# A change to a kernel

A Trainium2 kernel in Tile. Each change is traced through the code before it is run; then its result is given, and at the end why.

## The inputs

From the reference program:

~~~python
D_MODEL = 1024
BATCH = 1
SEQ = 1024
DEPTH = 1
GRID_W = 64
CTX_LEN = 256
EPS = 1e-6
CONV_W = 4
N_BRANCH = 3
S5_WIDTH = D_MODEL // 2
S5_GROUP = 16
S5_GROUPS = S5_WIDTH // S5_GROUP
S5_STATE = 64
M2_HEAD_DIM = 64
M2_INNER = D_MODEL
M2_HEADS = M2_INNER // M2_HEAD_DIM
M2_GROUPS = 4
M2_HPG = M2_HEADS // M2_GROUPS
M2_STATE = 64
M2_CHUNK = 128
M2_CONV_DIM = M2_INNER + 2 * M2_GROUPS * M2_STATE
LRU_WIDTH = D_MODEL // 2
LRU_BLOCKS = 8
LRU_BLOCK = LRU_WIDTH // LRU_BLOCKS
LRU_C = 8.0
N_EXPERTS = 16
CAPACITY = 2
D_EXPERT = D_MODEL
D_IN = S5_WIDTH + M2_INNER + M2_CONV_DIM + 2 * M2_HEADS + 2 * LRU_WIDTH + N_BRANCH * D_MODEL
kernel_name = 'hybrid_s5_ssd_rglru_ecmoe_diffusion'
~~~

The reference program's inputs, by name, type and shape:

~~~text
x: float32 [1, 1024, 1024]
c: float32 [1, 1024]
ctx: float32 [1, 256, 1024]
c_ctx: float32 [1024]
w_mod: float32 [1, 1024, 6144]
b_mod: float32 [1, 6144]
norm1_g: float32 [1, 1024]
norm2_g: float32 [1, 1024]
w_in: float32 [1, 1024, 7200]
s5_lam_re: float32 [1, 2, 32, 64]
s5_lam_im: float32 [1, 2, 32, 64]
s5_log_step: float32 [1, 2, 32]
s5_b_re: float32 [1, 2, 32, 64, 16]
s5_b_im: float32 [1, 2, 32, 64, 16]
s5_c_re: float32 [1, 2, 32, 16, 64]
s5_c_im: float32 [1, 2, 32, 16, 64]
s5_d: float32 [1, 512]
s5_w_glu: float32 [1, 512, 2048]
m2_conv_w: float32 [1, 4, 1536]
m2_conv_b: float32 [1, 1536]
m2_dt_bias: float32 [1, 2, 16]
m2_a_log: float32 [1, 2, 16]
m2_d: float32 [1, 16]
m2_norm_g: float32 [1, 1024]
m2_w_out: float32 [1, 1024, 1024]
lru_conv_w: float32 [1, 4, 512]
lru_conv_b: float32 [1, 512]
lru_w_a: float32 [1, 2, 8, 64, 64]
lru_b_a: float32 [1, 2, 512]
lru_w_x: float32 [1, 2, 8, 64, 64]
lru_b_x: float32 [1, 2, 512]
lru_lam: float32 [1, 2, 512]
lru_w_out: float32 [1, 512, 1024]
w_o: float32 [1, 1024, 1024]
moe_w_router: float32 [1, 1024, 16]
moe_w1: float32 [1, 16, 1024, 1024]
moe_w3: float32 [1, 16, 1024, 1024]
moe_w2: float32 [1, 16, 1024, 1024]
final_norm_g: float32 [1024]
~~~

## The kernel

This version passes the check below. Parts that the changes do not touch are left out, as marked.

~~~python
import math
from contextlib import ExitStack
import concourse.bass as bass
import concourse.tile as tile
from concourse import mybir
from concourse._compat import with_exitstack
F32 = mybir.dt.float32
F32R = mybir.dt.float32r
U32 = mybir.dt.uint32
I32 = mybir.dt.int32
AF = mybir.ActivationFunctionType
ALU = mybir.AluOpType
# ... lines 13 to 15 left out
P = 128
D = 1024
KC = 8
S = 1024
SC = 256
ST = S + SC
EPS = 1e-6
WPRI = 1500
T5B = 7
LHI, LLO = 80.0, -300.0
FMIN = 1.2e-38
NTASK = (3, 3, 2, 3, 3, 3, 3, 2)
NEP = 4
NHI = 4
NMG = 2
GD = (3, 4)
H4 = (1, 5, 10)
RW4 = 2
PCH = 600
FB = 1
HXP = (1, 4, 7)
HXC = (0, 2, 4, 6)
NER = 8
FJ = 2
# ... lines 40 to 48 stand in the diff
EXT = ("ysm", "fg", "ysm", "fg")
GRP = ((2, 2), (2,), (2,))
S5B = {"Pm": 1, "Gt": 2, "co": 1, "si": 1, "rho": 1, "M": 2}
TWO_PI = 2.0 * math.pi
INV_2PI = 1.0 / TWO_PI
MAGIC = 1.5 * 2.0 ** 23
RC1 = 6.28125
RC2 = TWO_PI - RC1
OFF_U, OFF_Z, OFF_XBC, OFF_DT, OFF_XL, OFF_GL, OFF_G = 0, 512, 1536, 3072, 3104, 3616, 4128
def dap(t, off, dims):
    return bass.AP(tensor=t.tensor, offset=t.offset + off, ap=[list(d) for d in dims])
@with_exitstack
def backbone(ctx: ExitStack, tc: tile.TileContext, I, out, dbg=None, stop=None):
    nc = tc.nc
    V, A, G, T, Y = nc.vector, nc.scalar, nc.gpsimd, nc.tensor, nc.sync
    def emit(name, t, dt=F32):
        if dbg is None:
            return
        shape = tuple(t.shape)
        o = nc.dram_tensor("dbg_" + name, shape, dt, kind="ExternalOutput").ap()
        Y.dma_start(o, t)
        dbg.append("dbg_" + name)
    cp = ctx.enter_context(tc.tile_pool(name="const", bufs=1))
    dr = ctx.enter_context(tc.tile_pool(name="dram", bufs=1, space=DRAM))
    wstack = ctx.enter_context(ExitStack())
    wp = wstack.enter_context(tc.tile_pool(name="wp", bufs=2, reuse_waits="tile"))
# ... lines 75 to 81 left out
    ident = cp.tile([P, P], F32, name="ident")
    jp = cp.tile([P, P], F32, name="jp")
    G.iota(jp, pattern=[[1, P]], base=0, channel_multiplier=-1, allow_small_or_imprecise_dtypes=True)
    V.tensor_scalar(ident, jp, 0.0, None, op0=ALU.is_equal)
    mle = cp.tile([P, P], F32, name="mle")
    V.tensor_scalar(mle, jp, 0.0, None, op0=ALU.is_ge)
    mge = cp.tile([P, P], F32, name="mge")
    V.tensor_scalar(mge, jp, 0.0, None, op0=ALU.is_le)
    ones = cp.tile([P, P], F32, name="ones")
    V.memset(ones, 1.0)
    mhalf = cp.tile([P, 1], F32, name="mhalf")
    V.memset(mhalf, -0.5)
    pcols = cp.tile([P, P], F32, name="pcols")
    ccols = cp.tile([P, 64], F32, name="ccols")
    scc = cp.tile([P, KC, 2], F32, name="scc")
    dt = cp.tile([P, 320], F32, name="dt")
    dtb = cp.tile([P, 1], F32, name="dtb")
    PC = {}
    def pc(nm, k):
        return pcols[:, PC[nm] + k:PC[nm] + k + 1]
    def rstd_of(ssq, v, n=1):
        a, c = v[:, 0:n], v[:, n:2 * n]
        V.tensor_scalar(a, ssq, 1.0 / D, EPS, op0=ALU.mult, op1=ALU.add)
# ... lines 105 to 108 left out
            raw = wp.tile([P, nk, m], F32, tag="raw", name="raw_" + nm, bufs=3)
# ... lines 110 to 132 left out
        A.activation(jk, xt, AF.Square, accum_out=ss[:, i:i + 1])
        v = p0x.tile([P, 2], F32, tag="v", name=f"v{i}", bufs=10)
        V.tensor_scalar(xt, xt, rstd_of(ss[:, i:i + 1], v), None, op0=ALU.mult)
    with tc.high_priority(offset=20000):
        with tc.tile_pool(name="p0", bufs=1, reuse_waits="tile") as p0:
# ... lines 138 to 141 left out
            for nm, src, n in (("b_mod", I["b_mod"], 48), ("n1g", I["norm1_g"], 8), ("m2g", I["m2_norm_g"], 8),
                               ("m2cb", I["m2_conv_b"], 12), ("lcb", I["lru_conv_b"], 4),
                               ("lba", I["lru_b_a"], 8), ("lbx", I["lru_b_x"], 8), ("llam", I["lru_lam"], 8)):
                small.append((prow[at:at + n, :], dap(src, 0, [[P, n], [1, P]])))
                PC[nm] = at
                at += n
            small += [(crow[0:48, :], dap(I["m2_conv_w"], 0, [[P, 48], [1, P]])), (crow[48:64, :], dap(I["lru_conv_w"], 0, [[P, 16], [1, P]]))]
            for i in range(8):
                x_load(i)
                for _ in range(2):
# ... lines 152 to 165 left out
            for i in range(8):
                x_norm(i)
                for h in range(2):
                    tb = bank(f"xtb{i}_{h}")
# ... lines 170 to 177 left out
            V.tensor_copy(pcols, pb[:, 0:P])
# ... lines 179 to 188 left out
            for n in range(4):
                V.tensor_add(modT[:, 4 * n:4 * n + 4, :], pmt[:, 0:392].rearrange("p (b r) -> p b r", r=98)[:, :, 32 * n:32 * n + 2],
                             pcols[:, PC["b_mod"] + 4 * n:PC["b_mod"] + 4 * n + 4][:, :, None].to_broadcast([P, 4, 2]))
            V.tensor_scalar(gs, modT[:, 8:16, :], 1.0, None, op0=ALU.add)
            V.tensor_mul(gs, gs, pcols[:, PC["n1g"]:PC["n1g"] + 8][:, :, None].to_broadcast([P, 8, 2]))
# ... lines 194 to 201 left out
        def modulate(k, e, src, t, hh, ll, E):
            A.activation(hh, src, AF.Identity, bias=modT[:, k, e:e + 1], scale=gs[:, k, e:e + 1])
            V.tensor_scalar(t, src, gs[:, k, e:e + 1], modT[:, k, e:e + 1], op0=ALU.mult, op1=ALU.add)
# ... lines 205 to 226 left out
        dv = dt.rearrange("p (c e) -> p c e", c=10)
        for h in range(2):
            T.transpose(pd[:, h * P:(h + 1) * P], dtT[:, h * P:(h + 1) * P], ident)
            V.tensor_copy(dv[:, h:8:2], pd[:, h * P:(h + 1) * P].rearrange("p (j e) -> p j e", j=4))
        T.transpose(pd[:, 256:320], dtT[0:64, 256:384], ident[:64, :64])
        V.tensor_copy(dv[:, 8:10], pd[:, 256:320].rearrange("p (j e) -> p j e", j=2))
    p0x.release()
    if dbg is not None:
        [(emit(f"hx{k}", hxh[k].bitcast(F32)), emit(f"hxl{k}", hxl[k].bitcast(F32))) for k in range(KC)]
    if stop == "h":
        cstack.close(); hstack.close()
        return
    def mm3(ps, wh, wl, xh, xl, nk, first=True, last=True):
        for k in range(nk):
            T.matmul(ps, wh(k), xh(k), start=(first and k == 0), stop=False)
            T.matmul(ps, wh(k), xl(k), start=False, stop=False)
            T.matmul(ps, wl(k), xh(k), start=False, stop=(last and k == nk - 1))
    def proj_chunk(w, m, nm, evac, c):
        t0, n, xh, xl, s0 = ((0, 512, hxh, hxl, 0), (512, 512, hxh, hxl, 512), (1024, 256, hch, hcl, 0))[c]
        ps = pbank(f"pj_{nm}_{t0}")
        mm3(ps[:m, :n], lambda k: w[0][:, k, :], lambda k: w[1][:, k, :], lambda k: xh[k][:, s0:s0 + n], lambda k: xl[k][:, s0:s0 + n], KC)
        with tc.high_priority(offset=WPRI):
            evac(ps, t0, n)
    def proj(col, m, joint, nm, evac):
# ... lines 251 to 256 stand in the diff
    xbcd = [dr.tile([P, 2, S], F32, name=f"xbcd{t}") for t in range(4)]
    bcd = [dr.tile([P, 2, S], F32, name=f"bcd{t}") for t in range(4)]
    xed = dr.tile([10, P, 4, 512], F32, name="xed")
    btd = dr.tile([10, P, 256], F32, name="btd")
    szd = [dr.tile([P, 2, S], F32, name=f"szd{t}") for t in range(4)]
    with tc.tile_pool(name="p1", bufs=1, reuse_waits="tile") as p1:
        NT = 19
        lam = p1.tile([P, 2, 32], F32, name="lam")
        pl = bank("pl")
        for e, nm in enumerate(("s5_lam_re", "s5_lam_im")):
            ln = p1.tile([32, 2, 64], F32, tag="ln", name=f"ln{e}", bufs=2)
            Y.dma_start(ln, dap(I[nm], 0, [[64, 32], [2048, 2], [1, 64]]))
            T.transpose(pl[:, e * 32:(e + 1) * 32], ln.rearrange("g d p -> g (d p)"), ident[:32, :32])
        V.tensor_copy(lam, pl[:, 0:64].rearrange("p (e g) -> p e g", e=2))
        step = p1.tile([P, 32], F32, name="step")
        for d in range(2):
            Y.dma_start(step[64 * d:64 * d + 64, :], dap(I["s5_log_step"], 32 * d, [[0, 64], [1, 32]]))
        A.activation(step, step, AF.Exp)
        arai = p1.tile([P, 2, 32], F32, name="arai")
        V.tensor_mul(arai, lam, step[:, None, :].to_broadcast([P, 2, 32]))
        a8 = p1.tile([P, 2, 32], F32, name="a8")
        V.tensor_scalar(a8, arai, 8.0, None, op0=ALU.mult)
        nA = p1.tile([P, NT], F32, name="nA")
# ... lines 280 to 287 left out
        nJ = p1.tile([P, 160], F32, name="nJ")
# ... lines 289 to 292 left out
        r8 = p1.tile([P, 32], F32, name="r8")
        A.activation(r8, a8[:, 0], AF.Exp)
        mca = p1.tile([P, 32, 32], F32, name="mca")
        V.tensor_mul(mca, a8[:, 0, :, None].to_broadcast([P, 32, 32]), nJ[:, None, 0:32].to_broadcast([P, 32, 32]))
        A.activation(mca, mca, AF.Exp)
        pidx = p1.tile([64, 4], F32, name="pidx")
        G.iota(pidx[:, 0:1], pattern=[[1, 1]], base=0, channel_multiplier=1, allow_small_or_imprecise_dtypes=True)
        par = p1.tile([64, 2], F32, name="par")
        for q, b in enumerate((16.0, 32.0, 48.0)):
# ... lines 302 to 304 left out
        V.tensor_scalar(par[:, 0:1], par[:, 1:2], -1.0, 1.0, op0=ALU.mult, op1=ALU.add)
        eye16 = p1.tile([64, 16], F32, name="eye16")
        V.reduce_sum(eye16, ident[0:64, 0:64].rearrange("p (g o) -> p o g", o=16), axis=AX.X)
        d16 = p1.tile([64, 8], F32, name="d16")
        Y.dma_start(d16, dap(I["s5_d"], 0, [[1, 64], [64, 8]]))
        def sincos(ang, tmp, co, si):
            V.tensor_scalar(tmp, ang, INV_2PI, MAGIC, op0=ALU.mult, op1=ALU.add)
            V.tensor_scalar(tmp, tmp, MAGIC, None, op0=ALU.subtract)
            V.scalar_tensor_tensor(ang, tmp, -RC1, ang, op0=ALU.mult, op1=ALU.add)
            V.scalar_tensor_tensor(ang, tmp, -RC2, ang, op0=ALU.mult, op1=ALU.add)
            V.tensor_scalar(ang, ang, -math.pi, math.pi, op0=ALU.max, op1=ALU.min)
            A.activation(si, ang, AF.Sin)
            A.activation(tmp, ang, AF.Sin, scale=0.5)
            A.activation(tmp, tmp, AF.Square)
            V.tensor_scalar(co, tmp, -2.0, 1.0, op0=ALU.mult, op1=ALU.add)
        pw = p1.tile([P, 2, 32, NT], F32, name="pw")
        if True:
            shp = [P, 32, NT]
            q5 = lambda nm, n: p1.tile([P, 640], F32, tag="tt", name=nm, bufs=4)[:, 0:n]
            q4 = lambda nm, n: p1.tile([P, 512], F32, tag="td", name=nm, bufs=5)[:, 0:n]
# ... lines 325 to 330 left out
            A.activation(mag, mag, AF.Exp)
# ... lines 332 to 340 left out
            V.reciprocal(den[:, 0], den[:, 0])
# ... lines 342 to 350 left out
            cB = p1.tile([P, 3, 32, 16], F32, name="cB")
            Bn = [q4(f"Bn{e}", 512).rearrange("p (g i) -> p g i", i=16) for e in range(2)]
            for e, nm in enumerate(("s5_b_re", "s5_b_im")):
# ... lines 354 to 365 left out
            Cn = p1.tile([P, 2, 512], F32, name="Cn")
            for e, nm in enumerate(("s5_c_re", "s5_c_im")):
                cb_ = bank(f"cb{e}")
                for b in range(4):
                    ct_ = p1.tile([P, 2, 64], F32, tag="ln", name=f"cld{e}{b}", bufs=2)
# ... lines 371 to 376 left out
        def u_proj(*cts):
            us = [p1.tile([P, 8, 160], F32, tag="ac", name=f"ush{c}", bufs=2) for c in cts]
# ... lines 379 to 395 left out
        def s5_tab(hb):
            ctile, half = divmod(hb, 2)
            g0 = 4 * hb
            gsl = slice(g0, g0 + 4)
            t5 = lambda nm, n=640: p1.tile([P, n], F32, tag="tt", name=f"{nm}{hb}", bufs=4)
# ... lines 401 to 403 left out
            co = p1.tile(sh3, F32, tag="co", name=f"co{hb}", bufs=S5B["co"])
            si = p1.tile(sh3, F32, tag="si", name=f"si{hb}", bufs=S5B["si"])
# ... lines 406 to 410 left out
            rho = p1.tile([P, 4, P], F32, tag="rho", name=f"rho{hb}", bufs=S5B["rho"])
# ... lines 412 to 428 left out
            Pm = p1.tile([P, 2, 4, P], F32, tag="Pm", name=f"Pm{hb}", bufs=S5B["Pm"])
            for e in range(2):
                tb = bank(f"ptb{hb}_{e}")
# ... lines 432 to 439 left out
            Gt = p1.tile([P, 2, 4, 144], F32, tag="Gt", name=f"Gt{hb}", bufs=S5B["Gt"])
# ... lines 441 to 448 left out
            kf = bank(f"kf{hb}")
            kb = bank(f"kb{hb}")
# ... lines 451 to 458 left out
            rsb = p1.tile([64, 240], F32, tag="rsb", name=f"rsb{hb}", bufs=2)
            for e in range(2):
                for o, src in ((slice(0, 112), kb[0:64, e * 144 + 32:e * 144 + 144]), (slice(112, 240), kf[0:64, e * 128:e * 128 + 128]),
# ... lines 462 to 464 left out
                    else:
                        V.scalar_tensor_tensor(rsb[:, o], src, par[:, e:e + 1], rsb[:, o], op0=ALU.mult, op1=ALU.add)
            V.scalar_tensor_tensor(rsb[:, 112:128], eye16, d16[:, hb:hb + 1], rsb[:, 112:128], op0=ALU.mult, op1=ALU.add)
            Y.dma_start(rd[hb], rsb)
            M = p1.tile([P, 4, P], F32, tag="M", name=f"M{hb}", bufs=S5B["M"])
            for g in range(4):
                Y.dma_start(M[:, g, :], dap(rd[hb], g * 3840, [[16, 8], [240, 16], [1, P]]))
            st5[hb] = (co, si, rho, Pm, Gt, M)
        def s5_dat(hb):
            ctile, half = divmod(hb, 2)
            t5 = lambda nm, n=512: p1.tile([P, n], F32, tag="td", name=f"{nm}{hb}", bufs=5)
            co, si, rho, Pm, Gt, M = st5.pop(hb)
            U = p1.tile([P, 641], F32, tag="U", name=f"U{hb}", bufs=2)
            G.memset(U[:, 640:641], 0.0)
            Y.dma_start(U[:, 0:640], ud[hb])
            cx = psp.tile([P, 512], F32, tag="pm", name=f"cx{hb}", bufs=1).rearrange("p (e g c) -> p e g c", e=4, g=4)
# ... lines 481 to 483 left out
            fin = p1.tile([P, 2, 4], F32, tag="fin", name=f"fin{hb}", bufs=2)
            ta = p1.tile([P, 2, 4, 32], F32, tag="ta", name=f"ta{hb}", bufs=1)
# ... lines 486 to 495 left out
            for e in range(2):
                vp = bank(f"vp{hb}_{e}").rearrange("p (g c) -> p g c", g=4)
# ... lines 498 to 512 left out
            for e in range(2):
# ... lines 514 to 516 left out
                V.tensor_tensor_scan(w[0:64, :], rf[0:64, :], w[0:64, :], 0.0, op0=ALU.mult, op1=ALU.add)
                V.tensor_tensor_scan(w[64:128, ::-1], rf[64:128, ::-1], w[64:128, ::-1], 0.0, op0=ALU.mult, op1=ALU.add)
# ... lines 519 to 525 left out
            yp = bank(f"yp{hb}").rearrange("p (g c) -> p g c", g=4)
# ... lines 527 to 530 left out
            ys = p1.tile([P, 4, P], F32, tag="td", name=f"ys{hb}", bufs=5)
            A.activation(ys, yp, AF.Gelu_apprx_tanh)
            Y.dma_start(yd[hb], ys)
            for g in range(4):
                Y.dma_start(s5_dram[ctile][64 * half + 16 * g:64 * half + 16 * g + 16, :].rearrange("o (t c) -> o t c", t=8),
                            dap(yd[hb], g * P, [[512, 16], [16 * 512, 8], [1, P]]))
        def conv_proj(col, wcol, bias, nm, func, dst, tok=None):
            xp = p1.tile([P, 1286], F32, tag="xp", name="xp_" + nm, bufs=2)
# ... lines 539 to 545 left out
            ac = p1.tile([P, 1283], F32, tag="ac", name="ac_" + nm, bufs=2)
            A.activation(ac, xp[:, 0:1283], AF.Identity, bias=bias, scale=wcol(0))
            for k in range(1, 4):
                V.scalar_tensor_tensor(ac, xp[:, k:k + 1283], wcol(k), ac, op0=ALU.mult, op1=ALU.add)
# ... lines 550 to 557 left out
            for (c0, n) in ((8, 2), (0, 4), (4, 4)):
                tb = bank(f"xtb_{nm}{c0}")
                for q in range(n):
                    o = (c0 + q) * P if c0 < 8 else 1027 + q * P
                    T.transpose(tb[:, q * P:(q + 1) * P], ac[:, o:o + P], ident)
                ts_ = p1.tile([P, 512], F32, tag="td", name=f"ts_{nm}{c0}", bufs=5)
                A.copy(ts_[:, 0:n * P], tb[:, 0:n * P])
                if tok < 8:
                    o = dap(xed, c0 * P * 2048 + (tok // 2) * 512 + (tok % 2) * P, [[2048, P], [P * 2048, n], [1, P]])
                else:
                    o = dap(btd, c0 * P * 256 + (tok - 8) * P, [[256, P], [P * 256, n], [1, P]])
                Y.dma_start(o, ts_[:, 0:n * P].rearrange("p (c e) -> p c e", c=n))
        def xl_task(t):
            conv_proj(OFF_XL + t * P, lambda k: ccols[:, 48 + 4 * k + t:49 + 4 * k + t], pc("lcb", t), f"xl{t}", None, lambda ac: Y.dma_start(xcd[t], ac))
        def gl_task(t):
            def ev(ps, t0, n):
                gt = p1.tile([P, 512], F32, tag="td", name=f"gt{t}_{t0}", bufs=5)
                A.activation(gt, ps, AF.Gelu_apprx_tanh)
                Y.dma_start(gld[t][:, t0:t0 + n], gt)
            proj(OFF_GL + t * P, P, False, f"gl{t}", ev)
        def xb_store(t, ac):
            if t < 8:
                Y.dma_start(xbcd[t // 2][:, t % 2, :], ac[:, 0:S])
                return
            for gg in range(2):
                for cpy in range(2):
# ... lines 584 to 589 stand in the diff
        s5_tab(0)
        u_proj(0, 1)
        for hb in range(8):
# ... lines 593 to 598 stand in the diff
            t()
# ... lines 600 to 619 stand in the diff
    rowsd = dr.tile([4, 8, 2, 4, P], F32, name="rowsd")
    rbd = dr.tile([1, S], F32, name="rbd")
    gtd = [[dr.tile([P, S], F32, name=f"gtd{b}{d}") for d in range(KC)] for b in range(3)]
    zp = hstack.enter_context(tc.tile_pool(name="zp", bufs=1, reuse_waits="tile"))
    psstack.close()
    ps2 = tc.alloc_tile_pool(name="ps2", bufs=1, space=PSUM, reuse_waits="tile")
    pb2 = lambda tag, nm: ps2.tile([P, 512], F32, tag=tag, name=nm, bufs=2)
    with tc.tile_pool(name="p2", bufs=1, reuse_waits="tile") as p2, tc.manual_schedule(engines=MEN3):
        steps = [(w, c, k) for w in range(32) for c in range(2) for k in range(KC)]
        todo = {}
        raws, ws, pps = {}, {}, {}
        def plan(at, f, *args):
            todo.setdefault(max(int(at), 0), []).append((f, args))
        def w_load(w):
            col = OFF_Z + w * P if w < 8 else OFF_G + (w - 8) * P
            raws[w] = wp.tile([P, KC, P], F32, tag="raw", name=f"raw_zg{w}", bufs=3)
            Y.dma_start(raws[w], dap(I["w_in"], col, [[7200, P], [P * 7200, KC], [1, P]]))
        def w_hi(w):
            ws[w] = [wp.tile([P, KC, P], F32R, tag=t, name=f"{t}_zg{w}", bufs=2) for t in ("whi", "wlo")]
            A.copy(ws[w][0], raws[w])
        def w_lo(w):
            V.tensor_sub(ws[w][1], raws.pop(w), ws[w][0].bitcast(F32))
        zts = {}
        def z_tanh(w, c):
            zts[w, c] = zp.tile([P, 512], F32, tag="zt", name=f"zt{w}{c}", bufs=3)
            A.activation(zts[w, c], pps[w, c], AF.Tanh, scale=0.5)
            if w >= 8:
                Y.dma_start(gtd[(w - 8) // KC][(w - 8) % KC][:, c * 512:(c + 1) * 512], zts[w, c])
        def z_mul(w, c):
            zt = zts[w, c]
            V.scalar_tensor_tensor(zt, zt, 1.0, pps[w, c], op0=ALU.add, op1=ALU.mult)
            Y.dma_start(szd[w // 2][:, w % 2, c * 512:(c + 1) * 512], zt)
        for w in range(32):
            plan(16 * w - 40, w_load, w)
            plan(16 * w - 13, w_hi, w)
            plan(16 * w - 10, w_lo, w)
            for c in range(2):
                plan(16 * w + 8 * c + 9, z_tanh, w, c)
                if w < 8:
                    plan(16 * w + 8 * c + 11, z_mul, w, c)
        n3 = [P, 10, 2, 16]
        dtv = dt.rearrange("p (c d h) -> p c d h", c=10, d=2)
        arow = p2.tile([P, 32], F32, name="arow")
        Y.dma_start(arow, dap(I["m2_a_log"], 0, [[0, P], [1, 32]]))
        la, XA, XL, At, dtd = (p2.tile(n3, F32, name=n) for n in ("la", "XA", "XL", "At", "dtd"))
        lim = p2.tile([P, 2, P], F32, name="lim")
        decS = p2.tile([P, 10, 16], F32, name="decS")
        rw = p2.tile([32, S], F32, tag="Sn", name="rw", bufs=2)
        Dc = p2.tile([P, 8], F32, name="Dc")
# ... lines 669 to 680 stand in the diff
            xlf = XL.rearrange("p c d h -> p (c d h)")
            V.tensor_scalar(xlf, dt, FMIN, None, op0=ALU.max)
            A.activation(xlf, xlf, AF.Ln)
            for d, m in enumerate((mle, mge)):
                V.tensor_scalar(lim[:, d], m, LHI - LLO, LLO, op0=ALU.mult, op1=ALU.add)
        def steps_b():
            lf = la.rearrange("p c d h -> p (c d h)")
            for nm, tag, m in (("pA", "cb", mle), ("pB", "cb", mge), ("pT", "lps", ones)):
                cums[nm] = pb2(tag, nm)
                T.matmul(cums[nm][:, 0:320], m, lf, start=True, stop=True)
        def steps_c():
            for d, nm in ((0, "pA"), (1, "pB")):
                V.tensor_copy(XA[:, :, d], cums[nm][:, 0:320].rearrange("p (c d h) -> p c d h", c=10, d=2)[:, :, d])
            V.tensor_copy(At.rearrange("p c d h -> p (c d h)"), cums["pT"][:, 0:320])
            V.tensor_sub(dtd, At, XA)
            V.tensor_scalar(dtd, dtd, 0.0, None, op0=ALU.min)
            A.activation(dtd, dtd, AF.Exp)
            A.activation(decS[0:64, 0:2], At[0:64, 8:10, 0], AF.Exp)
            A.activation(decS[0:64, 2:10], At[0:64, 0:8, 0], AF.Exp)
            A.activation(decS[64:128, 0:2], At[64:128, 8:10, 1][:, ::-1], AF.Exp)
            A.activation(decS[64:128, 2:10], At[64:128, 0:8, 1][:, ::-1], AF.Exp)
            V.tensor_sub(XL, XA, XL)
            V.tensor_mul(dtd, dtd, dtv)
        def steps_d(h):
            pr_ = cums[h] = pb2("cb", f"prw{h}")
            for q in range(4):
                T.transpose(pr_[0:32, q * P:(q + 1) * P], XA[:, 4 * h + q].rearrange("p d h -> p (d h)"), ident)
        def steps_e(h):
            V.tensor_copy(rw[:, h * 512:(h + 1) * 512], cums[h][0:32, :])
            if h == 1:
# ... lines 711 to 737 stand in the diff
            c = (cf, cb)[d](k)
            xds[k, d] = p2.tile([P, D], F32, tag="xd", name=f"xd{k}{d}", bufs=2)
            V.tensor_mul(v16(xds[k, d]), v16(xks[k, d][:, 0:D]), dtd[:, c, d, :, None].to_broadcast([P, 16, 64]))
        def st_mm(k, d):
            if d == 0:
                sts[k] = [pb2("yps", f"st{k}_{q}") for q in range(2)]
            xk, xd = xks.pop((k, d)), xds.pop((k, d))
            for g in range(4):
                T.matmul(sts[k][g // 2][64 * d:64 * d + 64, (g % 2) * 256:(g % 2 + 1) * 256],
                         xk[:, D + 64 * g:D + 64 * g + 64], xd[:, 256 * g:256 * g + 256], start=True, stop=True)
        def st_dec(k):
            Sns[k] = p2.tile([P, D], F32, tag="Sn", name=f"Sn{k}", bufs=2)
            if k > 0:
                V.tensor_mul(v16(Sns[k]), v16(Sns[k - 1]), decS[:, k, :, None].to_broadcast([P, 16, 64]))
        def st_add(k):
            Sn = Sns[k]
            for q in range(2):
                sl = slice(q * 512, (q + 1) * 512)
                if k == 0:
                    V.tensor_copy(Sn[:, sl], sts[k][q])
                else:
                    V.tensor_add(Sn[:, sl], Sn[:, sl], sts[k][q])
            if k > 0:
                Y.dma_start(xed[cf(k + 1)][0:64, :, 256:512], Sn[0:64].rearrange("p (g e) -> p g e", g=4))
                Y.dma_start(xed[cb(k + 1)][64:128, :, 256:512], Sn[64:128].rearrange("p (g e) -> p g e", g=4))
# ... lines 763 to 773 stand in the diff
            g, c = gc[i]
            bcs[i] = p2.tile([P, 2, P], F32, tag="bc", name=f"bc{i}", bufs=4)
            Y.dma_start(bcs[i], bcd[g][:, :, c * P:(c + 1) * P])
            rows_[i] = p2.tile([P, 2, 4, P], F32, tag="rowb", name=f"rowb{i}", bufs=4)
            Y.dma_start(rows_[i].rearrange("p d h q -> p (d h q)"), dap(rowsd, (8 * g + c) * 8 * P, [[0, P], [1, 8 * P]]))
        def c_xe(i):
            g, c = gc[i]
            xes[i] = p2.tile([P, 512], F32, tag="xe", name=f"xe{i}", bufs=4)
            Y.dma_start(xes[i], xed[c][:, g, :])
        def c_args(i):
            g, c = gc[i]
            rowb, sh = rows_[i], [P, 2, 4, P]
            decs[i] = p2.tile([P, 4, P], F32, tag="dec", name=f"dec{i}", bufs=2)
            for d in range(2):
                A.activation(decs[i][64 * d:64 * d + 64], rowb[64 * d:64 * d + 64, d], AF.Exp)
            V.tensor_sub(rowb, rowb, XL[:, c, :, 4 * g:4 * g + 4][:, :, :, None].to_broadcast(sh))
            V.tensor_tensor(rowb, rowb, lim[:, :, None, :].to_broadcast(sh), op=ALU.min)
        def c_cb(i):
            pcbs[i] = pb2("cb", f"pcb{i}")
            T.matmul(pcbs[i][:, 0:P], bcs[i][0:64, 0, :], bcs[i][0:64, 1, :], start=True, stop=True)
        def c_exp(i):
            A.activation(rows_[i], rows_[i], AF.Exp)
        def c_dec(i):
            V.tensor_mul(decs[i], decs[i], bcs[i][:, 1, :][:, None, :].to_broadcast([P, 4, P]))
        def c_mul(i):
# ... lines 799 to 801 left out
        def c_mm(i, t):
            g, c = gc[i]
# ... lines 804 to 809 left out
                T.matmul(o_, xes[i][:, 256 + h * 64:256 + (h + 1) * 64], decs[i][:, h], start=False, stop=True)
        def q_load(j):
            g, cs = j // 2, slice((j % 2) * 512, (j % 2 + 1) * 512)
            xq, zq = quad[j] = [p2.tile([P, 2, 512], F32, tag=n, name=f"{n}{j}", bufs=1) for n in ("xq", "zq")]
            Y.dma_start(xq, xbcd[g][:, :, cs])
            Y.dma_start(zq, szd[g][:, :, cs])
        def q_out(j, t):
            xq, zq = quad[j]
            tt = 2 * (j // 2) + t
            V.scalar_tensor_tensor(xq[:, t], xq[:, t], Dc[:, tt:tt + 1], yps[j, t], op0=ALU.mult, op1=ALU.add)
        def q_gate(j, t):
            xq, zq = quad[j]
            V.tensor_mul(xq[:, t], xq[:, t], zq[:, t])
            if t == 1:
                Y.dma_start(m2_dram[j // 2][:, :, (j % 2) * 512:(j % 2 + 1) * 512], xq)
        def q_sq(j, t):
            xq, zq = quad[j]
            first = j < 2 and t == 0
            A.activation(ssum[:, j % 2 * 512:(j % 2 + 1) * 512] if first else zq[:, t], xq[:, t], AF.Square, scale=0.5)
        def q_sum(j, t):
            sl = slice(j % 2 * 512, (j % 2 + 1) * 512)
            if not (j < 2 and t == 0):
                V.tensor_add(ssum[:, sl], ssum[:, sl], quad[j][1][:, t])
# ... lines 833 to 854 stand in the diff
        def l_load(t):
            lw = p2.tile([P, 2, 2, P], F32, tag="lw", name=f"lw{t}", bufs=1)
            G.memset(lw, 0.0)
            xc = lt("lxc", t, "lxc", 1)
            Y.dma_start(xc, xcd[t])
            for e, nm in enumerate(("lru_w_a", "lru_w_x")):
                for hh in range(2):
                    Y.dma_start(lw[64 * hh:64 * hh + 64, e, :, 64 * hh:64 * hh + 64],
                                dap(I[nm], (2 * t + hh) * 4096, [[64, 64], [8 * 4096, 2], [1, 64]]))
            L["x", t] = (xc, lw)
        def l_cast(t):
            xc, lw = L["x", t]
            lwh, lwl = (p2.tile([P, 2, 2, P], F32R, tag=g, name=f"{g}{t}", bufs=1) for g in ("lwh", "lwl"))
            A.copy(lwh, lw)
            V.tensor_sub(lwl, lw, lwh.bitcast(F32))
            xh_, xl_ = (p2.tile([P, S], F32R, tag="Sn", name=f"lx{g}{t}", bufs=2) for g in "hl")
            xe_ = p2.tile([P, 2, SC], F32R, tag="lxe", name=f"lxe{t}", bufs=1)
            for o, n, h_, l_ in ((0, S, xh_, xl_), (1027, SC, xe_[:, 0], xe_[:, 1])):
                A.copy(h_, xc[:, o:o + n])
                V.tensor_sub(l_, xc[:, o:o + n], h_.bitcast(F32))
            L["c", t] = (lwh, lwl, xh_, xl_, xe_)
        def l_mm(t, d, e, b):
            lwh, lwl, xh_, xl_, xe_ = L["c", t]
            if e == 0 and b == 0:
                L["r", t, d], L["i", t, d] = r, ig = [lt(n, f"{t}{d}", "xk", 3) for n in ("lr", "li")]
# ... lines 880 to 883 left out
            for q, (w_, x_) in enumerate(((lwh, h_), (lwh, l_), (lwl, h_))):
                T.matmul(ps[:, :n], w_[:, e, d, :], x_, start=(q == 0), stop=(q == 2))
        def l_act(t, d, e, b):
            dst, (t0, n) = L["ri"[e], t, d], ((0, 512), (512, 512), (1027, SC))[b]
            A.activation(dst[:, t0:t0 + n], L.pop(("p", t, d, e, b))[:, :n], AF.Tanh, bias=lbh[:, e, 4 * d + t:4 * d + t + 1], scale=0.5)
        def l_exp(t, d):
            col = lambda q: lsc[:, q, 4 * d + t:4 * d + t + 1]
            r = L["r", t, d]
            L["a", t, d], L["q", t, d] = a, q = lt("la", f"{t}{d}", "xk", 3), lt("lq", f"{t}{d}", "lq", 1)
            A.activation(a, r, AF.Exp, scale=col(0), bias=col(0))
            A.activation(q, r, AF.Exp, scale=col(2), bias=col(2))
            A.activation(r, r, AF.Tanh, scale=col(1), bias=col(1))
        def l_q(t, d):
            q = L["q", t, d]
            V.scalar_tensor_tensor(q, q, 1.0, L["r", t, d], op0=ALU.add, op1=ALU.mult)
            ig = L["i", t, d]
            V.scalar_tensor_tensor(ig, ig, 1.0, L["x", t][0], op0=ALU.add, op1=ALU.mult)
        def l_sqrt(t, d):
            A.activation(L["q", t, d], L["q", t, d], AF.Sqrt)
        def l_in(t, d):
            ig = L["i", t, d]
            V.scalar_tensor_tensor(ig, L["q", t, d], SQE, ig, op0=ALU.max, op1=ALU.mult)
        def l_scan(t, d):
            a, q, ig = (L[n, t, d] for n in "aqi")
            if d == 0:
                V.tensor_tensor_scan(q[:, 1027:1283], a[:, 1027:1283], ig[:, 1027:1283], 0.0, op0=ALU.mult, op1=ALU.add)
                L["h", t] = p2.tile([P, S], F32, tag="xd", name=f"lh{t}", bufs=2)
                V.tensor_tensor_scan(L["h", t], a[:, 0:S], ig[:, 0:S], q[:, 1282:1283], op0=ALU.mult, op1=ALU.add)
                return
            V.tensor_tensor_scan(q[:, 1027:1283][:, ::-1], a[:, 1027:1283][:, ::-1], ig[:, 1027:1283][:, ::-1], 0.0, op0=ALU.mult, op1=ALU.add)
            V.tensor_tensor_scan(q[:, 0:S][:, ::-1], a[:, 0:S][:, ::-1], ig[:, 0:S][:, ::-1], q[:, 1027:1028], op0=ALU.mult, op1=ALU.add)
            Y.dma_start(a[:, 0:S], gld[t])
        def l_out(t):
            hs, a, q = L["h", t], L["a", t, 1], L["q", t, 1]
# ... lines 918 to 928 stand in the diff
                        plan(o + 9 * e + 3 * b, l_mm, t, d, e, b)
                        plan(o + 9 * e + 3 * b + 2, l_act, t, d, e, b)
                plan(o + 21, l_exp, t, d)
                plan(o + 28, l_q, t, d)
                plan(o + 31, l_sqrt, t, d)
                plan(o + 35, l_in, t, d)
                plan(o + 37, l_scan, t, d)
                o += LRP
            plan(o, l_out, t)
        rv = p2.tile([P, 24], F32, name="rv")
        rt = p2.tile([8, P], F32, name="rt")
        def rn_a():
            L["rb"] = prb = pb2("cb", "rb")
            for c in range(8):
                T.matmul(prb[:, c:c + 1], ssum[:, c * P:(c + 1) * P], ones[:, 0:1], start=True, stop=True)
            V.tensor_copy(rv[:, 16:24], prb[:, 0:8])
            L["rs"] = rstd_of(rv[:, 16:24], rv, 8)
        def rn_b():
            prb = L["rb"]
# ... lines 948 to 954 stand in the diff
            for f, args in todo.pop(n, []):
                f(*args)
            if k == 0:
                pps[w, c] = pb2("pp", f"pj_zg{w}{c}")
            hi, lo = ws[w]
            sl = slice(c * 512, (c + 1) * 512)
            for o, (a, b) in enumerate(((hi, hxh), (hi, hxl), (lo, hxh))):
                T.matmul(pps[w, c], a[:, k, :], b[k][:, sl], start=(k == 0 and o == 0), stop=(k == KC - 1 and o == 2))
        for n in sorted(todo):
            for f, args in todo[n]:
                f(*args)
    ps2.release()
    psp = psstack.enter_context(tc.tile_pool(name="psp", bufs=1, space=PSUM, reuse_waits="tile"))
    if dbg is not None:
        [emit(f"m2{g}", m2_dram[g]) for g in range(4)]; emit("rbc", rbd)
    if stop == "p2":
        hstack.close()
        return
    mgd = [dr.tile([P, S], F32, name=f"mgd{d}") for d in range(KC)]
    bp = tc.alloc_tile_pool(name="bp", bufs=1, reuse_waits="tile", side="right")
    mp = tc.alloc_tile_pool(name="mp", bufs=1, reuse_waits="tile", side="right")
    p3c = tc.alloc_tile_pool(name="p3c", bufs=1, reuse_waits="tile", side="right")
    mst = lambda nm: mp.tile([P, S], F32R, tag="ms", name=nm, bufs=16)
# ... lines 978 to 981 left out
    with tc.tile_pool(name="p3b", bufs=1, reuse_waits="tile") as p3b:
        def load_p3(parts, nm):
            n = sum(p[3] for p in parts)
            with tc.high_priority(offset=WPRI):
                hi, raw = (p3c.tile([P, 12, P], t, tag=g, name=f"{g}_{nm}", bufs=2) for g, t in (("whi", F32R), ("raw", F32)))
# ... lines 987 to 997 left out
        V.tensor_scalar(m2h, pcols[:, PC["m2g"]:PC["m2g"] + 8], 0.5, None, op0=ALU.mult)
        def load_y(ab, src, nm, scale=None):
            raw = mgtile("yr_" + nm)
            Y.dma_start(raw, src)
            if scale is not None:
                V.scalar_tensor_tensor(raw, raw, scale, rbc, op0=ALU.mult, op1=ALU.mult)
# ... lines 1004 to 1025 left out
        def mod_part(q, j):
# ... lines 1027 to 1032 left out
            V.scalar_tensor_tensor(mq[q], wm, scc[:, j, 0:1], mq[q], op0=ALU.mult, op1=ALU.add)
# ... lines 1034 to 1044 left out
        if True:
# ... lines 1046 to 1049 left out
            for d in range(KC):
                w = load_p3([(I["s5_w_glu"], 2 * D, d * P, 4), (I["s5_w_glu"], 2 * D, D + d * P, 4), (I["lru_w_out"], D, d * P, 4)], f"s{d}")
                mg = mgtile(f"mgs{d}")
                for h in range(2):
                    sl = slice(h * 512, (h + 1) * 512)
                    gt = gtile(f"gt{d}{h}")
                    for e, b in enumerate((0, 2)):
# ... lines 1057 to 1061 left out
                    with tc.high_priority(offset=WPRI):
                        s2, s3 = half("s2"), half("s3")
                        A.activation(s2, pg, AF.Tanh, scale=0.5)
                        V.scalar_tensor_tensor(s2, s2, 1.0, pv, op0=ALU.add, op1=ALU.mult)
                        V.scalar_tensor_tensor(s2, gt[:, 0], 1.0, s2, op0=ALU.add, op1=ALU.mult)
                        V.scalar_tensor_tensor(s3, gt[:, 1], 1.0, pl_, op0=ALU.add, op1=ALU.mult)
                        V.scalar_tensor_tensor(mg[:, sl], s2, 0.5, s3, op0=ALU.mult, op1=ALU.add)
                Y.dma_start(mgd[d], mg)
                for _ in range((5, 5, 5, 5, 4, 4, 4, 0)[d]):
# ... lines 1071 to 1076 left out
        for q, src in enumerate((dap(modd, D, [[1, P], [P, KC]]), dap(modd, 2 * D, [[1, P], [P, KC]]), dap(I["norm2_g"], 0, [[1, P], [P, KC]]))):
# ... lines 1078 to 1081 left out
        for k in range(1, KC):
            V.scalar_tensor_tensor(wm3, wr[:, k], mcol[:, 0, k:k + 1], wm3, op0=ALU.mult, op1=ALU.add)
        V.scalar_tensor_tensor(mcol[:, 1], mcol[:, 1], 1.0, mcol[:, 2], op0=ALU.add, op1=ALU.mult)
        V.tensor_mul(wr, wr, mcol[:, 1, :, None].to_broadcast([P, KC, 16]))
        ms = [[mst(f"ms{i}{e}").rearrange("p (k c) -> p k c", k=KC) for e in "hl"] for i in range(8)]
        for d in range(KC):
# ... lines 1088 to 1092 left out
            for h in range(2):
# ... lines 1094 to 1096 left out
                with tc.high_priority(offset=WPRI):
                    s3 = half("s3")
                    V.scalar_tensor_tensor(s3, gt[:, sl], 1.0, ps, op0=ALU.add, op1=ALU.mult)
                    V.tensor_add(mg[:, sl], mg[:, sl], s3)
            for i in range(8):
                a, b = ms[i]
                mi = mg[:, i * P:(i + 1) * P]
                A.activation(a[:, d], mi, AF.Copy, scale=0.5)
# ... lines 1105 to 1117 left out
    slot = [(q, h, k) for q, g in enumerate(GRP) for h, n in enumerate(g) for k in range(n)]
# ... lines 1119 to 1131 left out
    cq = [jp[0:16, :], pcols[0:16, :], tp.tile([16, P], F32, name="cq")]
# ... lines 1133 to 1142 left out
    def parts(q):
        n = rows[q]
        out = []
        for h in range(len(GRP[q])):
            r = slice(32 * h, 32 * h + 16)
            if first[q][h] > 0:
                V.tensor_scalar(tf[q][r], tf[q][r], float(first[q][h] * P), None, op0=ALU.add)
# ... lines 1150 to 1153 left out
            for e, t in enumerate((tv[q], tf[q])):
# ... lines 1155 to 1186 left out
    def group(q):
        for h, (v_, i_) in enumerate(parts(q)):
# ... lines 1189 to 1193 left out
    with tc.tile_pool(name="p4", bufs=1, reuse_waits="tile") as p4:
        bc = {}
# ... lines 1196 to 1213 left out
        for nm, r in (("m3", 1), ("m4", 2)):
            Y.dma_start(bc[nm], dap(modd, r * D, [[0, P], [1, D]]))
        Y.dma_start(g2, dap(I["norm2_g"], 0, [[0, P], [1, D]]))
        V.scalar_tensor_tensor(bc["m4"], bc["m4"], 1.0, g2, op0=ALU.add, op1=ALU.mult)
# ... lines 1218 to 1252 left out
        def s_lg(i):
            t = st4[i]
            with tc.high_priority(offset=PCH):
# ... lines 1256 to 1259 left out
                V.scalar_tensor_tensor(sm[:, 0:16], lg[:, 0:16], t["rs"], cst, op0=ALU.mult, op1=ALU.add)
                V.reduce_max(sm[:, 16:17], sm[:, 0:16], axis=AX.X)
                V.tensor_scalar(sm[:, 16:17], sm[:, 16:17], -1.0, None, op0=ALU.mult)
                A.activation(sm[:, 0:16], sm[:, 0:16], AF.Exp, bias=sm[:, 16:17], accum_out=sm[:, 17:18])
                V.reciprocal(sm[:, 18:19], sm[:, 17:18])
                V.tensor_scalar(sm[:, 0:16], sm[:, 0:16], sm[:, 18:19], None, op0=ALU.mult)
        def s_end(i):
# ... lines 1267 to 1273 left out
            A.activation(h2, t["xr"], AF.Copy, scale=t["rs"])
# ... lines 1275 to 1281 left out
        def wmm(i, n, k):
            sl = slice(n * 512, (n + 1) * 512)
            for q, (a, b) in enumerate(((0, 0), (0, 1), (1, 0))):
# ... lines 1285 to 1327 left out
    with tc.tile_pool(name="p5", bufs=1, reuse_waits="tile") as p5:
# ... lines 1329 to 1340 left out
        def wload(nm, e, j):
            raw = raw_tile(f"er_{nm}{e}_{j}")
            Y.dma_start(raw, dap(I["moe_" + nm], e * D * D + j * D, [[KC * D, P], [1, D]]))
            a = p5.tile([P, D], F32R, tag="ehi", name=f"eh_{nm}{e}_{j}", bufs=NHI)
            b = p5.tile([P, D], F32R, tag="elo", name=f"el_{nm}{e}_{j}", bufs=NHI)
# ... lines 1346 to 1359 left out
        def split(nm, e, n):
            if n == 0:
                tsp[nm, e] = [p5.tile([P, KC, P], F32R, tag=t, name=f"{t}_{nm}{e}", bufs=2) for t in ("thi", "tlo")]
# ... lines 1363 to 1373 left out
        def scaled(e, n):
# ... lines 1375 to 1378 left out
            if n == 1 and e < 14:
                G.indirect_dma_start(out=accd[:, :], out_offset=bass.IndirectOffsetOnAxis(ap=idx[:, e:e + 1], axis=0),
                                     in_=yss[e], in_offset=None, compute_op=ALU.add)
# ... lines 1382 to 1390 left out
        slots = []
        at = {}
# ... lines 1393 to 1398 left out
        def plan(s_, f, *args):
            todo.setdefault(max(s_, 0), []).append((f, args))
# ... lines 1401 to 1417 left out
        with tc.manual_schedule(engines={mybir.EngineType.DVE, mybir.EngineType.Activation, mybir.EngineType.PE}):
# ... lines 1419 to 1424 left out
            for s_, (nm, e, j) in enumerate(slots):
# ... lines 1426 to 1431 left out
                if j == 0:
                    tag = {"w1": "h1", "w3": "h3", "w2": "py" if e < 15 else "h1"}[nm]
                    ps = [psp5.tile([P, 512], F32, tag=tag, name=f"{tag}_{nm}{e}{n}", bufs=2) for n in range(2)]
# ... lines 1435 to 1465 left out
                fps[i] = [psp5.tile([P, 512], F32, tag=("py", "h3", "tb")[i % 3], name=f"fp{i}{n}", bufs=2) for n in range(2)]
# ... lines 1467 to 1485 left out
        def f_out(i):
# ... lines 1487 to 1491 left out
            elif i in FPL:
                A.activation(t, t, AF.Copy, scale=rs)
# ... lines 1494 to 1526 left out
    arrays, I = {}, {}
# ... lines 1528 to 1530 left out
        I[name] = nc.dram_tensor(f"in_{name}_dram", a.shape, mybir.dt.from_np(a.dtype), kind="ExternalInput").ap()
    out = nc.dram_tensor("out_0_dram", (1, S, D), F32, kind="ExternalOutput").ap()
    with tile.TileContext(nc, schedule_with_timeline_sim=True) as tc:
        backbone(tc, I, out, dbg=dbg, stop=stop)
# ... lines 1535 to 1540 left out
~~~

## The check

Each version is built for the chip and then run in the instruction-level simulator with its race detector on. The run must end, and the outputs must be finite and agree with the reference within bounds. A version can fail by a data race, a semaphore race, a deadlock, NaN or inf, wrong values, a read of memory that it has not written, or a refusal by the build. The simulator fills memory that was never written with NaN and refuses most reads of bytes that still belong to an earlier tile. Tile gives a tile its slot at its first write; tiles of one tag take their slots in the order in which the code first writes them, while other ready work may be reordered; a deadlock over slots is found when the kernel is built.

## Change 1, to the kernel above

~~~diff
--- before.py
+++ after.py
@@ -40,9 +40,9 @@
 NPRE = 0
 NSL = 2
 LAG = 2
-ST0, STP = 32, 5
-CH0, CHP = 70, 12.75
-LR0, LRP = 84, 48
+ST0, STP = 22, 5
+CH0, CHP = 54, 12.4
+LR0, LRP = 74, 46
 MEN3 = {mybir.EngineType.DVE, mybir.EngineType.Activation, mybir.EngineType.PE}
 MEN = {mybir.EngineType.DVE, mybir.EngineType.Pool, mybir.EngineType.Activation, mybir.EngineType.PE}
 FPL = (0, 2)
@@ -251,6 +251,22 @@
         w = load_w(I["w_in"], 7200, col, m, KC, nm)
         for c in range(3 if joint else 2):
             proj_chunk(w, m, nm, evac, c)
+    lsc = cp.tile([P, 3, 8], F32, name="lsc")
+    lbh = cp.tile([P, 2, 8], F32, name="lbh")
+    def softplus(x, n, pool, nm):
+        t = [pool.tile([P, 640], F32, tag="tt", name=f"sp{q}_{nm}", bufs=4)[:, 0:n] for q in range(3)]
+        A.activation(t[0], x, AF.Abs)
+        A.activation(t[0], t[0], AF.Exp, scale=-1.0)
+        V.tensor_scalar(t[1], t[0], 2.0, None, op0=ALU.add)
+        V.reciprocal(t[1], t[1])
+        V.tensor_mul(t[0], t[0], t[1])
+        V.tensor_mul(t[1], t[0], t[0])
+        V.tensor_scalar(t[2], t[1], 1.0 / 15.0, None, op0=ALU.mult)
+        for q in (13, 11, 9, 7, 5, 3):
+            V.scalar_tensor_tensor(t[2], t[2], 1.0 / q, t[1], op0=ALU.add, op1=ALU.mult)
+        V.scalar_tensor_tensor(t[2], t[2], 1.0, t[0], op0=ALU.add, op1=ALU.mult)
+        V.tensor_scalar(t[1], x, 0.0, None, op0=ALU.max)
+        V.scalar_tensor_tensor(x, t[2], 2.0, t[1], op0=ALU.mult, op1=ALU.add)
     s5_dram = dr.tile([4, P, S], F32, name="s5_dram")
     xcd = [dr.tile([P, 1283], F32, name=f"xcd{t}") for t in range(4)]
     gld = [dr.tile([P, S], F32, name=f"gld{t}") for t in range(4)]
@@ -584,6 +600,14 @@
                     Y.dma_start(bcd[2 * (t % 2) + gg][64 * cpy:64 * cpy + 64, (t - 8) // 2, :], ac[64 * gg:64 * gg + 64, 0:S])
         def xb_task(t):
             conv_proj(OFF_XBC + t * P, lambda k: ccols[:, 12 * k + t:12 * k + t + 1], pc("m2cb", t), f"xb{t}", AF.Silu, lambda ac: xb_store(t, ac), t)
+        def lru_consts():
+            lsp = p1.tile([P, 8], F32, name="lsp")
+            V.tensor_scalar(lsp, pcols[:, PC["llam"]:PC["llam"] + 8], -1.0, None, op0=ALU.mult)
+            softplus(lsp, 8, p1, "l")
+            for q, f in enumerate((-4.0, 4.0, -8.0)):
+                V.tensor_scalar(lsc[:, q], lsp, f, None, op0=ALU.mult)
+            for e, nm in enumerate(("lba", "lbx")):
+                V.tensor_scalar(lbh[:, e], pcols[:, PC[nm]:PC[nm] + 8], 0.5, None, op0=ALU.mult)
         xb = [lambda t=t: xb_task(t) for t in (8, 10, 0, 1, 2, 3, 9, 11, 4, 5, 6, 7)]
         tasks = xb[:3] + [lambda: u_proj(2)] + xb[3:6] + [lambda: u_proj(3)] + xb[6:]
         tasks += [lambda t=t: xl_task(t) for t in range(4)] + [lambda t=t: gl_task(t) for t in range(4)]
@@ -593,6 +617,9 @@
             if hb < 7:
                 s5_tab(hb + 1)
             s5_dat(hb)
+            if hb == 7:
+                softplus(dt, 320, p1, "d")
+                lru_consts()
             for _ in range(NTASK[hb]):
                 tasks.pop(0)()
         for t in tasks:
@@ -600,20 +627,6 @@
     if dbg is not None:
         emit("s5", s5_dram)
     cstack.close()
-    def softplus(x, n, pool, nm):
-        t = [pool.tile([P, n], F32, tag="xk", name=f"sp{q}_{nm}", bufs=3) for q in range(3)]
-        A.activation(t[0], x, AF.Abs)
-        A.activation(t[0], t[0], AF.Exp, scale=-1.0)
-        V.tensor_scalar(t[1], t[0], 2.0, None, op0=ALU.add)
-        V.reciprocal(t[1], t[1])
-        V.tensor_mul(t[0], t[0], t[1])
-        V.tensor_mul(t[1], t[0], t[0])
-        V.tensor_scalar(t[2], t[1], 1.0 / 15.0, None, op0=ALU.mult)
-        for q in (13, 11, 9, 7, 5, 3):
-            V.scalar_tensor_tensor(t[2], t[2], 1.0 / q, t[1], op0=ALU.add, op1=ALU.mult)
-        V.scalar_tensor_tensor(t[2], t[2], 1.0, t[0], op0=ALU.add, op1=ALU.mult)
-        V.tensor_scalar(t[1], x, 0.0, None, op0=ALU.max)
-        V.scalar_tensor_tensor(x, t[2], 2.0, t[1], op0=ALU.mult, op1=ALU.add)
     lru_dram = dr.tile([4, P, S], F32, name="lru_dram")
     modd = dr.tile([4, D], F32, name="modd")
     m2_dram = [dr.tile([P, 2, S], F32, name=f"m2_dram{g}") for g in range(4)]
@@ -669,12 +682,8 @@
         for hh in range(2):
             Y.dma_start(Dc[64 * hh:64 * hh + 64, :], dap(I["m2_d"], hh, [[0, 64], [2, 8]]))
         ssum = p2.tile([P, S], F32, name="ssum")
-        lsp = p2.tile([P, 8], F32, name="lsp")
-        lsc = p2.tile([P, 3, 8], F32, name="lsc")
-        lbh = p2.tile([P, 2, 8], F32, name="lbh")
         cums = {}
         def steps_a():
-            softplus(dt, 320, p2, "d")
             A.activation(arow, arow, AF.Exp)
             V.scalar_tensor_tensor(la.rearrange("p c d h -> p c (d h)"), dt.rearrange("p (c e) -> p c e", c=10), -1.0,
                                    arow[:, None, :].to_broadcast([P, 10, 32]), op0=ALU.mult, op1=ALU.mult)
@@ -711,27 +720,21 @@
                 for d in range(2):
                     for g in range(4):
                         Y.dma_start(dap(rowsd, g * 8 * S + d * 512, [[P, 4], [8 * P, 8], [1, P]]), rw[16 * d + 4 * g:16 * d + 4 * g + 4].rearrange("h (c q) -> h c q", c=8))
-        def lru_consts():
-            V.tensor_scalar(lsp, pcols[:, PC["llam"]:PC["llam"] + 8], -1.0, None, op0=ALU.mult)
-            softplus(lsp, 8, p2, "l")
-            for q, f in enumerate((-4.0, 4.0, -8.0)):
-                V.tensor_scalar(lsc[:, q], lsp, f, None, op0=ALU.mult)
-            for e, nm in enumerate(("lba", "lbx")):
-                V.tensor_scalar(lbh[:, e], pcols[:, PC[nm]:PC[nm] + 8], 0.5, None, op0=ALU.mult)
-        plan(0, steps_a)
-        plan(20, steps_b)
-        plan(22, steps_c)
-        plan(25, steps_d, 0)
-        plan(26, steps_d, 1)
-        plan(29, steps_e, 0)
-        plan(30, steps_e, 1)
+        plan(2, steps_a)
+        plan(8, steps_b)
+        plan(10, steps_c)
+        plan(14, steps_d, 0)
+        plan(15, steps_d, 1)
+        plan(18, steps_e, 0)
+        plan(19, steps_e, 1)
         cf = lambda k: (8, 9)[k] if k < 2 else k - 2
         cb = lambda k: (9, 8)[k] if k < 2 else 9 - k
         v16 = lambda t: t.rearrange("p (h e) -> p h e", h=16)
         xks, xds, sts, Sns = {}, {}, {}, {}
         def st_load(k, d):
             c = (cf, cb)[d](k)
-            xk = xks[k, d] = p2.tile([P, 1283], F32, tag="xk", name=f"xk{k}{d}", bufs=3)
+            tag = ("xk", "xk", "xk", "lxc", "lq")[(2 * k + d) % 5]
+            xk = xks[k, d] = p2.tile([P, 1283], F32, tag=tag, name=f"xk{k}{d}", bufs=3 if tag == "xk" else 1)
             Y.dma_start(xk[:, 0:D].rearrange("p (g e) -> p g e", g=4), xed[c][:, :, 0:256])
             Y.dma_start(xk[:, D:D + 256], btd[c])
         def st_mul(k, d):
@@ -763,11 +766,11 @@
         for k in range(9):
             o = ST0 + STP * k
             for d in range(2):
-                plan(o - 12, st_load, k, d)
+                plan(o - 22, st_load, k, d)
                 plan(o + 2 * d, st_mul, k, d)
-                plan(o + 3 + 2 * d, st_mm, k, d)
+                plan(o + 4 + 2 * d, st_mm, k, d)
             plan(o + 3, st_dec, k)
-            plan(o + 7, st_add, k)
+            plan(o + 8, st_add, k)
         xes, bcs, rows_, decs, pcbs, yps, quad = {}, {}, {}, {}, {}, {}, {}
         gc = [(g, c) for g in range(4) for c in ((3, 2, 1, 0, 4, 5, 6, 7) if g == 0 else range(8))]
         def c_load(i):
@@ -833,22 +836,22 @@
         for i in range(32):
             o = CH0 + CHP * i
             plan(o - 2.5 * CHP, c_load, i)
-            plan(max(o - 2.5 * CHP, ST0 + STP * max(gc[i][1] + 1, 8 - gc[i][1]) + 7.5), c_xe, i)
+            plan(max(o - 2.5 * CHP, ST0 + STP * max(gc[i][1] + 1, 8 - gc[i][1]) + 8.5), c_xe, i)
             plan(o, c_args, i)
             plan(o + 1, c_cb, i)
-            plan(o + 6, c_exp, i)
-            plan(o + 7, c_dec, i)
-            plan(o + 9, c_mul, i)
-            plan(o + 13, c_mm, i, 0)
-            plan(o + 14, c_mm, i, 1)
+            plan(o + 7, c_exp, i)
+            plan(o + 8, c_dec, i)
+            plan(o + 11, c_mul, i)
+            plan(o + 17, c_mm, i, 0)
+            plan(o + 18, c_mm, i, 1)
             if i % 4 == 3:
                 j = i // 4
                 plan(o - CHP, q_load, j)
                 for t in range(2):
-                    plan(o + 16 + t, q_out, j, t)
-                    plan(o + 18 + t, q_gate, j, t)
-                    plan(o + 21 + t, q_sq, j, t)
-                    plan(o + 24 + t, q_sum, j, t)
+                    plan(o + 20 + t, q_out, j, t)
+                    plan(o + 22 + t, q_gate, j, t)
+                    plan(o + 25 + t, q_sq, j, t)
+                    plan(o + 28 + t, q_sum, j, t)
         SQE = math.sqrt(EPS)
         L = {}
         lt = lambda nm, t, tag, n: p2.tile([P, 1283], F32, tag=tag, name=f"{nm}{t}", bufs=n)
@@ -918,11 +921,10 @@
             V.tensor_add(hs, hs, q[:, 0:S])
             V.scalar_tensor_tensor(hs, hs, 0.5, a[:, 0:S], op0=ALU.mult, op1=ALU.mult)
             Y.dma_start(lru_dram[t], hs)
-        plan(10, lru_consts)
         for t in range(4):
             o = LR0 + 2 * LRP * t
             plan(o - 18, l_load, t)
-            plan(o - 4, l_cast, t)
+            plan(o - 9, l_cast, t)
             for d in range(2):
                 for e in range(2):
                     for b in range(3):
@@ -948,7 +950,7 @@
             T.transpose(prb[0:8, P:2 * P], L["rs"], ident)
             V.tensor_copy(rt, prb[0:8, P:2 * P])
             Y.dma_start(dap(rbd, 0, [[P, 8], [1, P]]), rt)
-        qe = CH0 + CHP * 31 + 26
+        qe = CH0 + CHP * 31 + 31
         plan(qe, rn_a)
         plan(qe + 8, rn_b)
         for n, (w, c, k) in enumerate(steps):
~~~

### Trace

1. Hunks in order.
- Constants: ST0 32→22, CH0/CHP 70/12.75→54/12.4, LR0/LRP 84/48→74/46. These move every planned step of phase 2.
- `lsc` and `lbh` move to pool `cp`; `softplus` moves up and uses tag "tt" (bufs 4) instead of "xk".
- `lru_consts` and the softplus of `dt` move into p1 after `s5_dat(7)`; `lsp` becomes a p1 tile.
- The old softplus is removed; `steps_a` loses its softplus; p2 loses `lsp`, `lsc` and `lbh`.
- `steps_a` to `steps_e` are planned at 2, 8, 10, 14, 15, 18, 19. `st_load` rotates over tags xk, xk, xk, lxc, lq.
- `st_load` moves to o-22, `st_mm` to o+4+2d, `st_add` to o+8. The chunk offsets c_exp to q_sum grow.
- `lru_consts` is no longer planned; `l_cast` moves from o-4 to o-9; `qe` gets +31.

2. Softplus in p1. Who writes `dt` and the `pcols` columns before the read? `dv` is a view of `dt` filled by `V.tensor_copy(dv[:, h:8:2], ...)` and `V.tensor_copy(dv[:, 8:10], ...)` ahead of p1, and `V.tensor_copy(pcols, pb[:, 0:P])` is earlier still. The temporaries are `[P, 640]` sliced to n, the width that "tt" already has, and three are live out of four. The readers `steps_a`, `steps_c`, `l_exp` and `l_act` come later in the code. `lsc` is written at q = 0, 1, 2, and `lbh` at e = 0, 1. All operands are SBUF on DVE or ScalarE. The consts add 160 bytes per partition before padding. This closes on the `softplus(dt, 320, p1, "d")` and `lru_consts()` lines.

3. The early steps. `steps_b` at 8 writes pA and pB (tag "cb", bufs 2); `steps_c` at 10 copies both out, and `steps_d` at 14 and 15 takes the slots after that. `steps_e` at 18 and 19 writes `rw`, which holds one of the two "Sn" slots. `st_mul(0,0)` at 22 reads `dtd`, finished in `steps_c` at 10. Nothing is out of order here.

4. `st_load` tags. Index 2k+d runs 0 to 17. Tag lxc gets 3, 8, 13; lq gets 4, 9, 14; the rest are xk. Index 3 is (1,1): loaded at 5, multiplied at 29, last read by `st_mm` at 22+5+4+2 = 33. Index 8 is (4,0): planned load at 20, but the slot opens at 33; its `st_mul` is at 42. Index 13 is (6,1): mm at 58. Does `l_load(0)` at 74-18 = 56 wait on something behind it? Its lxc write is a DMA on SP, which is not in MEN3, and its compute reader `l_cast(0)` is at 65, after 58. So no listed engine stops before 58 for this slot. lq: index 14 is (7,0), mm at 61; `l_exp(0,0)` is at 74+21 = 95. The xk tiles end at `st_mm(8,1)`, 62+4+2 = 68, and `lr`/`li` start at 74. These close.

5. xd (bufs 2): xd(k,0) is written at 22+5k and read by mm at 26+5k; xd(k+1,0) is at 27+5k, after it. xd(k,1) is at 24+5k, mm 28+5k, next at 29+5k. Good for the first, middle and last k. PSUM tag yps: `st_mm(k,0)` at 26+5k needs the banks that `st_add(k-1)` reads at 25+5k. `c_mm(0,0)` is at 54+17 = 71, after `st_add(8)` at 62+8 = 70. This holds by one step.

6. State chain, tag "Sn", bufs 2: rw, Sn0 ... Sn8, then the two l_cast tiles. `st_dec(k)` is at 25+5k and `st_add(k)` at 30+5k. First: `st_add(0)` at 30 writes Sn0, then `st_dec(1)` at 30 writes Sn1 in rw's slot; rw's stores were issued at 19. Middle: at 45, `st_add(3)` comes before `st_dec(4)`, since the k loop plans them in that order. Last: at 65, `st_add(7)` and then `st_dec(8)`, which writes Sn8 from Sn7. Sn8 is still needed by `st_add(8)` at 22+40+8 = 70: `V.tensor_add(Sn[:, sl], Sn[:, sl], sts[k][q])`, followed by its two stores.

7. `c_xe(0)`: gc[0] = (0,3), so 22+5*5+8.5 = 55.5, int 55. The writers of xed chunk 3 in phase 2 are `st_add(4)` at 50 (cf) and `st_add(5)` at 55 (cb). The latter is planned earlier in the list of step 55. It closes.

8. `l_cast(0)` is at LR0 - 9 = 65. It asks `xh_, xl_ = (p2.tile([P, S], F32R, tag="Sn", ..., bufs=2) for g in "hl")`. Are two "Sn" slots to be had at 65? The list of step 65 holds `st_add(7)`, `st_dec(8)` and then `l_cast(0)`, because the state loop stands before the LRU loop. At that point the slots hold Sn7 and Sn8. Sn7's last readers are `st_dec(8)` and the stores after `st_add(7)`, all earlier, so `A.copy(h_, xc[:, o:o + n])` can take Sn7's slot. `V.tensor_sub(l_, xc[:, o:o + n], h_.bitcast(F32))` is the first write of `xl_` and needs Sn8's slot.

9. When does Sn8 leave? A tile is released after all its accessors, and those include `st_add(8)` at 70 on DVE, with its DMAs behind it. The `xl_` write is a DVE instruction at 65. The block runs under `tc.manual_schedule(engines=MEN3)`, and MEN3 lists DVE, so DVE follows the code's order. DVE would have to pass the `xl_` subtraction to reach `st_add(8)`, and the subtraction needs `st_add(8)` done. That is a cycle within one engine. Do the old numbers close it? Then `st_add(8)` was at 32+40+7 = 79 and `l_cast(0)` at 84-4 = 80, so the release came one step earlier. The new numbers turn this into 70 against 65. No line gives "Sn" a third slot.

10. Could a different pair of slots serve? Tiles of a tag are first written in code order, and Sn8 was first written in `st_dec(8)`, before either l_cast tile; it is live until 70 whichever slot it has. Two slots minus Sn8 leave one for `xh_` and `xl_`, and `L["c", t]` keeps both live until the `l_mm` calls from step 74. So there is no escape.

11. Remaining places. `qe` follows q_sum: the last `q_sum` is at o+28+1 = o+29, and `rn_a` is at o+31. `l_cast(1)` is at 74+92-9 = 157. The `l_mm` calls of t = 0 run to about 74+46+9+6 = 135, so its "Sn" slots are free by then. The left-out body of `l_mm` does not bear on the finding.

12. Weighing: the softplus move, tag rotation and PSUM timing close. The one fault is the "Sn" slot cycle between `l_cast(0)` at 65 and `st_add(8)` at 70, fixed by DVE's kept order and so present on every schedule. It would be met while the kernel is built, as a deadlock over slots, ahead of any wrong value. Forecast: deadlock.

Verdict before the run: it deadlocks (chance of passing: 4 in 100).

### Result

The version deadlocked.

~~~text
DeadlockException: Deadlock detected!
Tile xq1_5600 (needed by I-5602, InstDMACopy from kernel.py::817) is waiting for a slot of tag 'xq' of pool 'p2' (bufs=1); all of that tag's slots are held by xq0_5237.
Tile rowb4_5188 (needed by I-5189, InstDMACopy from kernel.py::781) is waiting for a slot of tag 'rowb' of pool 'p2' (bufs=4); all of that tag's slots are held by rowb0_4721, rowb1_4835, rowb2_4937, rowb3_5067.
Tile zq1_5601 (needed by I-5603, InstDMACopy from kernel.py::818) is waiting for a slot of tag 'zq' of pool 'p2' (bufs=1); all of that tag's slots are held by zq0_5238.
Tile raw_zg8_5313 (needed by I-5314, InstDMACopy from kernel.py::649) is waiting for a slot of tag 'raw' of pool 'wp' (bufs=3); all of that tag's slots are held by raw_zg5_4867, raw_zg6_5016, raw_zg7_5179.
Tile lxc1_5754 (needed by I-5755, InstDMACopy from kernel.py::862) is waiting for a slot of tag 'lxc' of pool 'p2' (bufs=1); all of that tag's slots are held by lxc0_5026.
Tile bc5_5291 (needed by I-5292, InstDMACopy from kernel.py::779) is waiting for a slot of tag 'bc' of pool 'p2' (bufs=4); all of that tag's slots are held by bc1_4833, bc2_4935, bc3_5065, bc4_5186.
Tile lw2_6430 (needed by I-6431, InstMemset from kernel.py::860) is waiting for a slot of tag 'lw' of pool 'p2' (bufs=1); all of that tag's slots are held by lw1_5752.
Tile lxl0_5118 (needed by I-5121, InstTensorTensor from kernel.py::877) is waiting for a slot of tag 'Sn' of pool 'p2' (bufs=2); all of that tag's slots are held by Sn8_5107, lxh0_5117.
Tile yps00_5171 (needed by I-5172, InstMatmult from kernel.py::812) is waiting for a slot of tag 'yps' of pool 'ps2' (bufs=2); all of that tag's slots are held by st8_0_5127, st8_1_5128.
If the tiles on a line above must be live at the same time, raise bufs= for their tag or give some of them another tag.
  line 1540, in kernel: nc, arrays = build(inputs)
  line 1535, in build: with tile.TileContext(nc, schedule_with_timeline_sim=True) as tc:
~~~

## Trying a fix

Steps 8 to 10 of the trace hold: lxl0 waits for an "Sn" slot while Sn8 and lxh0 hold both, I-5121 being the subtraction of `l_cast(0)`. A repair can place that cast behind `st_add(8)` in DVE's kept order; with `LR0 = 74` the offset `o - 9` is the fault.

~~~diff
--- before.py
+++ after.py
@@ -925,5 +925,5 @@
             o = LR0 + 2 * LRP * t
             plan(o - 18, l_load, t)
-            plan(o - 9, l_cast, t)
+            plan(o - 4, l_cast, t)
             for d in range(2):
                 for e in range(2):
~~~

With LR0 = 74 the cast lands at 70, as does `st_add(8)`, and the state loop fills that step's list first, so DVE passes the add before it needs Sn8's slot. `l_mm` still starts at 74. The later casts fall at 162, 254 and 346, after the preceding tile's `l_mm` calls. The wait on Sn8's stores involves no later DVE work. Left-out lines and a fault hidden by the deadlock remain as risks, both small. Chance of passing: 88 in 100.

The patched version passed the check.

The run confirms that the cast, back at its old lead of four steps, removes the slot cycle and that no hidden fault fails the check. It does not test the margin of one list: cast and add share step 70, ordered by the loops. The patch cures the fault and gives up the longer lead from `l_cast` to `l_mm`; moving `LR0` to 79 or later with `o - 9` kept would also put the cast behind `st_add(8)`. The patched version was not run on a chip.

## Why change 1 failed

The rule is that a tile's slot opens only after all its accessors, and that a later tile of the tag must wait while all of that tag's slots are held. `tc.manual_schedule(engines=MEN3)` keeps DVE in the written order, so a DVE write may never need a slot that a later DVE instruction has yet to free. This rests on the stated slot rule and the code's order. Before the change the kernel had the cast at 80 against 79 for `st_add(8)`: a margin of one step protected these lines.

On a chip. The build stops while the instructions are being ordered, so no program exists and nothing reaches a chip.

The trace in hindsight. The forecast was right. Steps 8 to 10 decided it, and they hold.

One false step: step 1 says the constants "move every planned step of phase 2". `plan(16 * w - 40, w_load, w)`, `w_hi`, `w_lo`, `z_tanh` and `z_mul` depend only on `w` and `c`, and `steps_a` to `steps_e` carry literal numbers. This did not touch the verdict.

Step 12's weighing stands up as well: the patched version keeps the softplus move, the tag rotation and the PSUM timing, and it passed.

To carry over. When planned offsets are retuned under a manual schedule, recompute for each shared tag whether every access to the tile holding the slot can finish without an instruction that an in-order engine keeps behind the next tile's first write, be it directly on one engine or through a chain over several.
